# A change to a kernel

A Trainium2 kernel in raw Bass. Each change is traced through the code before it is run; then its result is given, and at the end why.

## The inputs

From the reference program:

~~~python
D_MODEL = 1024
BATCH = 1
SEQ = 256
DEPTH = 2
N_MEM = 256
HEAD_DIM = 64
MIX_WIDTH = 3 * D_MODEL // 4
MIX_HEADS = MIX_WIDTH // HEAD_DIM
MEM_HEADS = 4
MEM_WIDTH = MEM_HEADS * HEAD_DIM
NSA_KV_GROUPS = 4
NSA_GROUP_SIZE = MIX_HEADS // NSA_KV_GROUPS
KV_WIDTH = NSA_KV_GROUPS * HEAD_DIM
CMP_BLOCK = 32
CMP_STRIDE = 16
CMP_HIDDEN = 2 * HEAD_DIM
SEL_BLOCK = 64
SEL_TOPN = 16
WINDOW = 512
NSA_Q_BLOCK = 64
FORCE_SCORE = 1.0e4
NSA_IN = MIX_WIDTH + 6 * KV_WIDTH + 3 * MIX_HEADS + MEM_WIDTH
DECAY_LORA = 64
ICLR_LORA = 64
GATE_LORA = 160
RW_SHIFT = 3 * MIX_WIDTH + DECAY_LORA + ICLR_LORA + GATE_LORA
RW_IN = RW_SHIFT + MEM_WIDTH
GN_EPS = 64e-5
FFN_HIDDEN = -(-8 * D_MODEL // (3 * 256)) * 256
N_NSA = (DEPTH + 1) // 2
N_RWKV = DEPTH // 2
RMS_EPS = 1e-6
NEG_INF = -1e30
DEPTH_2 = 1
CHUNK = 128
N_SGU_GROUPS = 8
SGU_WIDTH = D_MODEL
SGU_GROUP_DIM = SGU_WIDTH // N_SGU_GROUPS
N_HEADS = 8
HEAD_DIM_2 = 128
ATTN_WIDTH = N_HEADS * HEAD_DIM_2
Q_BLOCK = 128
def setup_inputs(seed=0):
    out = dict(first_inputs(seed))
    for name, value in second_inputs(seed + 1).items():
        if name != "x":
            out[name + "_2"] = value
    return out
def setup_inputs(seed=0):
    import zlib
    import numpy as np
    out = dict(_drawn_inputs(seed))
    spreads = {}
    factors = {'norm_mem': 7.099,
     'rw_w2': 50.981,
     'rw_k_k': 24.576,
     'rw_lnx_b': 14.573,
     'nsa_gate_b': 3.416,
     'rw_a2': 3.084,
     'rw_k_a': 6.412,
     'rw_lnx_w': 7.101}
    for name, (base, spread) in spreads.items():
        noise = np.random.default_rng([zlib.crc32(name.encode()), seed]).standard_normal(out[name].shape)
        drawn = base * np.exp(spread * noise) if base else spread * noise
        out[name] = __import__('jax').numpy.asarray(drawn.astype(out[name].dtype))
    for name, factor in factors.items():
        out[name] = (out[name] * factor).astype(out[name].dtype)
    return out
~~~

## The kernel

This version passes the check below. Parts that the changes do not touch are left out, as marked.

~~~python
import math
from contextlib import ExitStack
import numpy as np
import concourse.bass as bass
from concourse import mybir
F32 = mybir.dt.float32
F32R = mybir.dt.float32r
ALU = mybir.AluOpType
ACT = mybir.ActivationFunctionType
AX = mybir.AxisListType
P = 128
D = 1024
S = 256
QT = S // P
KT = D // P
DH = 64
H = 12
G = 4
R = H // G
# ... lines 20 to 24 left out
CH = 64
NT = H * DH // P
# ... lines 27 to 40 left out
    c = 2 ** int(math.floor(math.log2(n)))
    s = pow2(c)
    if c < n:
        s = s + pow2(2 * c)[0::2][: n - c]
    return [float(np.float32(v)) for v in s]
SLOPES = alibi_slopes(H)
def head_of(p, i):
    gp, r = divmod(i, R)
    return (2 * gp + p) * R + r
def shape_constants():
    i = np.arange(P)[:, None]
    t = np.arange(P)[None, :]
    parts = {}
    parts["ident"] = (i == t)
    row, col = i % CH, np.arange(CH)[None, :]
    parts["wkv_mask"] = np.concatenate([row < col, row <= col], 1)
    for s in (1, 2, 4, 8, 16, 32):
        parts[f"merge{s}"] = (row // (2 * s) == col // (2 * s)) & (row % (2 * s) < s) & (col % (2 * s) >= s)
    parts["chunk_ident"] = row == col
    parts["head_ones"] = (i // DH) == (t // DH)
    heads_of = 2 * np.arange(NT)[None, :, None] + i[:, :, None] // DH
    parts["head_sel"] = (heads_of == np.arange(H)[None, None, :]).reshape(P, -1)
    parts["tri"] = i <= t
    parts["ones"] = np.ones((P, P))
    dist, causal = [], []
    for qt in range(QT):
        k = np.arange((qt + 1) * P)[None, :]
        d = (qt * P + i) - k
        dist.append(np.where(d >= 0, -d, NEG))
        causal.append(np.where(d >= 0, 0.0, NEG))
    parts["dist"] = np.concatenate(dist, 1)
    parts["causal"] = np.concatenate(causal, 1)
    parts["chunk_keep"] = np.broadcast_to((np.arange(S)[None, :] % CH) != 0, (P, S))
    end = np.arange(16)[None, :] * CMP_STRIDE + CMP_BLOCK - 1
    dist, mask = np.zeros((P, QT, 16)), np.zeros((P, QT, 16))
    for qt in range(QT):
        d = qt * P + i - end
        dist[:, qt] = np.where(d >= 0, -d, NEG)
        mask[:, qt] = (d >= 0) & (np.arange(16)[None, :] < NCMP)
    parts["cmp_dist"] = dist.reshape(P, -1)
    parts["cmp_mask"] = mask.reshape(P, -1)
    slopes = np.array([[[SLOPES[head_of(p, j)] for j in range(NT)]] * QT for p in range(2)])
    parts["slopes"] = np.broadcast_to(slopes.reshape(1, -1), (P, 2 * QT * NT))
    parts["q_scale"] = np.concatenate([np.repeat(DH ** -0.5 / slopes[p, 0:1], DH, 0) for p in range(2)], 0)
    parts["dup"] = np.concatenate([i == p * DH + t % DH for p in range(2)], 1)
    parts["head_back"] = (2 * np.arange(NT)[None, :, None] + t[:, None, :] // DH == i[:, :, None]).reshape(P, -1)
    at, cols = {}, 0
    for name, a in parts.items():
        at[name] = (cols, a.shape[1])
        cols += a.shape[1]
    return at, np.ascontiguousarray(np.concatenate([np.asarray(a, np.float32) for a in parts.values()], 1))
VEC = {}
for _n, _k in (("norm1", 16), ("norm_mem", 16), ("norm2", 16), ("mix_pre_g_2", 8), ("ffn_pre_g_2", 8),
               ("rw_w0", 6), ("rw_a0", 6), ("rw_k_k", 6), ("rw_k_a", 6), ("rw_r_k", 6),
               ("rw_lnx_w", 6), ("rw_lnx_b", 6), ("rw_mu", 20)):
    VEC[_n] = (sum(k for _, k in VEC.values()), _k)
MU_LAST = sum(k for _, k in VEC.values())
MU_TAIL = 32
def kernel_program(nc, T, out):
    ctx = ExitStack()
    with ctx:
        build(nc, T, out, ctx)
def build(nc, T, out, ctx):
    def sb(name, n):
        return ctx.enter_context(nc.sbuf_tensor(name, [P, n], F32))
    sems = {}
    def sem(name):
        if name not in sems:
            sems[name] = ctx.enter_context(nc.semaphore(name))
        return sems[name]
    CAT, cst_np = shape_constants()
    base = (nc.sbuf_base + 63) // 64 * 64
    fixed_at = [0]
    def place(name, n, at=None, dtype=F32):
        if at is None:
            column = fixed_at[0]
            fixed_at[0] += (n + 7) // 8 * 8
        else:
            column = SHARED + at
        assert base + 4 * (column + n) <= nc.sbuf_usable_end
# ... lines 121 to 133 stand in the diff
    vec = place("vec", P)
    cmp_w2 = place("cmp_w2", 2 * DH)
    kmem1 = place("kmem1", 2 * S)
    vmem1 = place("vmem1", QT * 256)
    qmem = place("qmem", 2 * S)
    sbuf_s = place("sbuf_s", 2 * 512)
    sbuf_p = place("sbuf_p", 2 * 512)
    sbuf_pt = place("sbuf_pt", 2 * 512)
    zshift = place("zshift", 2 * 2 * (S + 1))
    zdelta = place("zdelta", 2 * S)
    small = place("small", 512)
    row_scale = place("row_scale", S)
    diagonal = place("diagonal", 2 * P).rearrange("p (q t) -> p q t", q=QT)
    fixed_at[0] += (ACT_HI - fixed_at[0]) % LINE
    SHARED = fixed_at[0]
    ARENA = 28672
    arena = place("arena", ARENA, 0)
    W_HI, W_LO = 0, SPLITS * SLOT
    w_hi = place("w_hi", SPLITS * SLOT, W_HI, F32R)
    w_lo = place("w_lo", SPLITS * SLOT, W_LO, F32R)
    FREE = 2 * SPLITS * SLOT
    hT_hi = place("hT_hi", FT * S, FREE, F32R)
    hT_lo = place("hT_lo", FT * S, FREE + FT * S, F32R)
    HT_END = FREE + 2 * FT * S
    x_tm = x_res.rearrange("p (q c) -> p q c", q=QT)
# ... lines 159 to 169 stand in the diff
        return cst[0:rows, o:o + n]
    ident = C("ident")
    def V(name, i):
        if name == "block2":
            return gain2[:, i:i + 1]
        o, _ = VEC[name]
        return vec[:, o + i:o + i + 1]
    arena_at = [0]
    def take(n):
        a = arena[:, arena_at[0]:arena_at[0] + n]
        arena_at[0] += n
        assert arena_at[0] <= ARENA
        return a
    small_at = [0]
    def tiny(n):
        a = small[:, small_at[0]:small_at[0] + n]
        small_at[0] += n
        assert small_at[0] <= 512
        return a
    arena_at[0] = HT_END
    silu = take(2 * S).rearrange("p (b t) -> p b t", b=2)
    hidden = take(2 * S).rearrange("p (b t) -> p b t", b=2)
    L2_START = arena_at[0]
    arena_at[0] = FREE
    qT = take(NT * S).rearrange("p (i t) -> p i t", i=NT)
    kcvT = take(2 * 2 * S).rearrange("p (v g t) -> p v g t", v=2, g=2)
    kselT = take(2 * S).rearrange("p (g t) -> p g t", g=2)
    kwinT = take(2 * S).rearrange("p (g t) -> p g t", g=2)
    vsel = take(QT * 256).rearrange("p (q c) -> p q c", q=QT)
    vwin = take(QT * 256).rearrange("p (q c) -> p q c", q=QT)
    kmem0 = take(2 * S)
    vmem0 = take(QT * 256)
    blocks = take(2 * CMP_BLOCK // 2 * 4 * NCMP).rearrange("p (v l g n) -> p v l g n", v=2, l=CMP_BLOCK // 2, g=4)
    hid = take(2 * 4 * NCMP).rearrange("p (v n) -> p v n", v=2)
    kcb = take(2 * NCMP)
    vcb = take(256)
    s_cmp = take(2 * QT * NT * 16).rearrange("p (h q i n) -> p h q i n", h=2, q=QT, i=NT)
    p_cmpT = take(8 * 384).rearrange("p (u c) -> p u c", u=8)
    posT = take(64)
    pos_rows = take(P)
    vec_rows = take(P)
    gate_b = take(3 * H)
    arena_at[0] = MEM = (arena_at[0] + 7) // 8 * 8
    memory = take(2 * KT * S), take(2 * KT * S)
    cmp_w1 = memory[1].rearrange("p (v l e) -> p v l e", v=2, l=CMP_BLOCK // 2)
    gates = tiny(QT * 3 * H).rearrange("p (q c) -> p q c", q=QT)
    rsum = tiny(2 * 12).rearrange("p (u q) -> p u q", q=QT)
    nmax = tiny(2 * 12).rearrange("p (u q) -> p u q", q=QT)
    coef = tiny(2 * 12).rearrange("p (u q) -> p u q", q=QT)
    PAIRS = [("sel", i) for i in range(NT)] + [("win", i) for i in range(NT)] + [("mem0", i) for i in range(2)]
    pair_sum = tiny(4 * len(PAIRS)).rearrange("p (s h q) -> p s h q", h=2, q=QT)
    pair_max = tiny(4 * len(PAIRS)).rearrange("p (s h q) -> p s h q", h=2, q=QT)
    pair_coef = tiny(4 * len(PAIRS)).rearrange("p (s h q) -> p s h q", h=2, q=QT)
    ssq = tiny(2 * 10).rearrange("p (r q) -> p r q", q=QT)
    rms = tiny(2 * 10).rearrange("p (r q) -> p r q", q=QT)
    c_cmp = tiny(24)
    m_cmp = tiny(24)
    vecs2 = tiny(16)
    gain2 = tiny(8)
    row_total = tiny(2)
    half_sum = tiny(4).rearrange("p (q a) -> p q a", q=QT)
    mem_fm = tuple(tiles(place(f"mem_{part}", KT * S, MEM + m * KT * S, F32R)) for m, part in enumerate(("hi", "lo")))
    def heads_fm():
        return take(NT * S).rearrange("p (i t) -> p i t", i=NT)
    arena_at[0] = 0
    sc = [take(H * 4 * CH).rearrange("p (u b t) -> p u b t", u=H, b=4) for _ in range(2)]
    ems = [take(4 * CH).rearrange("p (u t) -> p u t", u=4) for _ in range(3)]
    cms = [take(4 * CH).rearrange("p (u t) -> p u t", u=4) for _ in range(3)]
    assert arena_at[0] <= FREE
    arena_at[0] = FREE
    ar = take(2 * NT * S).rearrange("p (b i t) -> p b i t", b=2, i=NT)
    kk, r_fm = ar[:, 0], ar[:, 1]
    b_fm = iclr = heads_fm()
    k_fm = kraw = heads_fm()
    v_fm = heads_fm()
    g_fm = heads_fm()
    bonus = heads_fm()
    AFTER = arena_at[0]
    sg, csum, e_in = heads_fm(), heads_fm(), heads_fm()
    lora = take(3 * S).rearrange("p (i t) -> p i t", i=3)
    cross = take(QT * 256).rearrange("p (q c) -> p q c", q=QT)
    knorm = take(S)
    assert arena_at[0] <= ARENA - 4 * H * DH
    e_neg = rows_tm[:, 0:NT * S].rearrange("p (i t) -> p i t", i=NT)
    arena_at[0] = AFTER
# ... lines 255 to 261 stand in the diff
    y_fm = rows_tm[:, 0:NT * S].rearrange("p (i t) -> p i t", i=NT)
    u_tm = sbuf_p[:, 0:H * DH]
    state = sbuf_pt[:, 0:2 * NT * DH].rearrange("p (b i v) -> p b i v", b=2, i=NT)
    zt = arena[:, AFTER:AFTER + NT * S].rearrange("p (i t) -> p i t", i=NT)
    kk_sq = bonus
    mix_fm = zt
    arena_at[0] = ARENA - 4 * H * DH
    head_back = take(H * DH)
    rw_wa2 = take(H * DH)
    rw_g2 = take(2 * H * DH)
    VEC_DMAS, SMALL_DMAS = len(VEC) + 1, 4
    arena_at[0] = L2_START
    gains = take(4 * D).rearrange("p (g c) -> p g c", g=4)
    GAIN = {"final_norm": 0, "sgu_norm_g_2": 1, "mix_post_g_2": 2, "ffn_post_g_2": 3}
    u_g = take(QT * D).rearrange("p (q c) -> p q c", q=QT)
    v_a = take(QT * D)
    ws_raw = v_a[:, 0:NFH * P].rearrange("p (g t) -> p g t", g=NFH)
    v_a = v_a.rearrange("p (q c) -> p q c", q=QT)
    arena_at[0] = FREE
    q2, k2 = tiles(take(KT * S)), tiles(take(KT * S))
    logf = take(16).rearrange("p (q h) -> p q h", q=QT)
    tmpf = take(48).rearrange("p (a q h) -> p a q h", a=3, q=QT)
    ccum = take(S)
    sel = take(NFH * P).rearrange("p (h t) -> p h t", h=NFH)
    sga = take(QT * D).rearrange("p (q c) -> p q c", q=QT)
    sgb = take(QT * D).rearrange("p (q c) -> p q c", q=QT)
    v_n = take(QT * D).rearrange("p (q c) -> p q c", q=QT)
    assert arena_at[0] <= L2_START
    scaled = zshift[:, 0:1024].rearrange("p (b t) -> p b t", b=2)
    wsT = zshift[:, 0:NFH * P].rearrange("p (g t) -> p g t", g=NFH)
    narrow = zdelta[:, 0:S]
    bn = tiny(24)
    mv = tiny(8)
    b_forget = tiny(8)
    bank = [ctx.enter_context(nc.psum_tensor(f"bank{i}", [P, 512], F32)) for i in range(8)]
    number, uses, slots = {}, {}, []
    turn_of, fills, lower = [0, 0], [0] * 8, [3]
    def unit(name, banks=1, slot=None, upper=False, at=None):
        number[name] = len(number)
        uses[name] = []
        for n in range(banks):
            if at is not None:
                uses[name].append((at + n, fills[at + n]))
                fills[at + n] += 1
                continue
            b = 4 + turn_of[1] % 4 if upper else turn_of[0] % lower[0]
            turn_of[upper] += 1
            uses[name].append((b, fills[b]))
            fills[b] += 1
        if slot:
            slots.append((name, slot))
    def align():
        turn_of[0] += -turn_of[0] % 4
    def cols(w, a, b):
        return w[:, a:b].rearrange("(k p) n -> p k n", p=P)
    def slot_cols(w, a, b):
        return lambda dst: [(dst[:, 0:KT * (b - a)].rearrange("p (k n) -> p k n", k=KT), cols(w, a, b))]
    def slot_rows(w, j):
        return lambda dst: [(dst.rearrange("p (k n) -> p k n", k=2),
                             w[2 * j * P:(2 * j + 2) * P, :].rearrange("(k p) n -> p k n", p=P))]
    def slot_pair(wa, a, wb, b):
        return lambda dst: [
            (dst.rearrange("p (k n) -> p k n", k=KT)[:, :, 0:P], cols(wa, a, a + P)),
            (dst.rearrange("p (k n) -> p k n", k=KT)[:, :, P:2 * P], cols(wb, b, b + P))]
    def slot_q(w, j):
        def loads(dst):
            d = dst.rearrange("p (k n) -> p k n", k=KT)
            for a in range(2):
                for p in range(2):
                    h = head_of(p, 2 * j + a)
                    yield (d[:, :, a * P + p * DH:a * P + (p + 1) * DH], cols(w, h * DH, (h + 1) * DH))
        return loads
    def ffn_units(tag, wa, a0, wb, b0, wo):
        for j in range(FT):
            unit(f"{tag}_in{j}", 1, slot_pair(wa, a0 + j * P, wb, b0 + j * P))
            if j == 0:
                unit(f"scale_{tag}", upper=True)
        for j in range(FT // 2):
            unit(f"{tag}_out{j}", 4 if j == 0 else 0, slot_rows(wo, j), upper=True)
        align()
    nsa = T["nsa_w_in"][0]
    MW = H * DH
# ... lines 344 to 347 left out
    proj |= {"gl": slot_cols(nsa, GL, GL + 3 * H), "qm0": slot_cols(nsa, GL + 3 * H, GL + 3 * H + 256)}
# ... lines 349 to 365 left out
    ffn_units("f0", T["w_ffn_in"][0], 0, T["w_ffn_in"][0], FFN, T["w_ffn_out"][0])
# ... lines 367 to 436 left out
    ffn_units("f1", T["w_ffn_in"][1], 0, T["w_ffn_in"][1], FFN, T["w_ffn_out"][1])
# ... lines 438 to 463 left out
    ffn_units("f2", T["w_gate_2"][0], 0, T["w_up_2"][0], 0, T["w_down_2"][0])
    SCALES = ["f0", "z", "f1", "b", "f2"]
# ... lines 466 to 475 left out
    width |= {"gl": KT * 3 * H, "sf": KT * NFH, "z10": KT * P}
# ... lines 477 to 492 left out
        b, before = uses[name][i]
# ... lines 494 to 502 left out
        b, before = uses[name][i]
# ... lines 504 to 507 left out
    hid_base = {"f0": 0, "f1": FT, "f2": 2 * FT}
# ... lines 509 to 556 left out
    def _(sp):
# ... lines 558 to 561 left out
        for n, (name, loads) in enumerate(slots):
            if n >= RING:
                sp.wait_ge(sem("lo_ready"), PIECES * (n - RING + 1))
            if name == "f0_in4":
                sp.wait_ge(*filled("f0_in0"))
                for dst, src in ((head_back[0:H, :], cst_d[0:H, CONSTANTS:]), (rw_wa2[0:DH, :], T["rw_w2"][0]), (rw_wa2[DH:P, :], T["rw_a2"][0]),
# ... lines 568 to 592 left out
    def _(pool):
# ... lines 594 to 604 left out
        for pr in PR:
            pool.wait_ge(*evacuated(f"sc{pr}_2_1"))
            for li, s in enumerate(MERGES):
                for gi in range(3):
# ... lines 609 to 612 left out
                    pool.tensor_tensor(
                        cms[gi], sc[pr][:, gi * 4:(gi + 1) * 4, 0, :],
                        C(f"merge{s}").unsqueeze(1).to_broadcast((P, 4, CH)), ALU.mult).then_inc(tick(own, "merge_part"), 1)
    @block.tensor
    def _(pe):
# ... lines 618 to 630 left out
        def fm_unit(name, act, half=None):
            if half != 1:
                begin(name)
            n = width[name] // KT
            w = split(name, KT)
            for c in range(0, n, P):
                if half is not None and half != c // P:
                    continue
                for k in range(KT):
                    if c == 0:
                        tile_ready(k)
                        if k % (KT // PIECES) == 0:
                            piece(name, k // (KT // PIECES))
                    ins = product(bank_of(name)[0:min(n, P), c * 2:c * 2 + S], [a[:, k, c:min(c + P, n)] for a in w],
                                  [a[:, k, :] for a in act], k == 0, k == KT - 1)
            if half != 0:
                ins.then_inc(unit_done, 1)
        def tm_unit(name, act, half=None):
            if half != 1:
                begin(name)
            n = width[name] // KT
            w = split(name, KT)
            for qt in range(QT):
                if half is not None and half != qt:
                    continue
                for k in range(KT):
                    if qt == 0:
                        tile_ready(k)
                        if k % (KT // PIECES) == 0:
                            piece(name, k // (KT // PIECES))
                    ins = product(bank_of(name)[:, qt * 256:qt * 256 + n],
                                  [a[:, k, qt * P:(qt + 1) * P] for a in act], [a[:, k, :] for a in w],
                                  k == 0, k == KT - 1)
# ... lines 664 to 731 left out
        def tile_ready(k):
            if expected[0] is not None and k % 2 == 0:
                pe.wait_ge(sem("fm_lo"), expected[0] + k // 2 + 1)
                if k == KT - 2:
                    expected[0] = None
        def all_ready():
            for k in range(0, KT, 2):
# ... lines 739 to 785 left out
        def ffn(tag):
            for j in range(FT):
                fm_unit(f"{tag}_in{j}", fm_of[tag])
# ... lines 789 to 792 left out
        def wkv():
            half = [slice(q * CH, (q + 1) * CH) for q in range(2)]
# ... lines 795 to 803 left out
            def chunk_scores(pr):
                for j in range(3):
                    begin(f"sc{pr}_{j}_0"), begin(f"sc{pr}_{j}_1")
                    for a in range(2):
                        i = 2 * j + a
                        for q in range(2):
                            tok = slice((2 * pr + q) * CH, (2 * pr + q + 1) * CH)
# ... lines 811 to 817 left out
            def first_sums(pr):
# ... lines 819 to 827 left out
                for gi in range(3):
# ... lines 829 to 831 left out
                    for a in range(4):
                        for q in range(2):
                            ins = pe.matmul(bank_of(name)[half[q], a * CH:(a + 1) * CH], tt[pr][half[q], 4 * gi + a, :],
                                            C("chunk_ident")[half[q], :], start=True, stop=True)
                    ins.then_inc(unit_done, 1)
            def merge_left(pr, li):
                s = MERGES[li]
                for gi in range(3):
# ... lines 840 to 846 left out
                    for a in range(4):
                        for q in range(2):
                            ins = pe.matmul(bank_of(name)[half[q], a * CH:(a + 1) * CH], cms[gi][half[q], a, :],
                                            tms[gi][half[q], a, :], start=True, stop=True)
                    ins.then_inc(unit_done, 1)
            def merge_right(pr, li):
                s = MERGES[li]
                for gi in range(3):
# ... lines 855 to 857 left out
                    for turned in range(2 if s < 32 else 1):
                        for a in range(4):
                            for q in range(2):
                                e, t = ems[gi][half[q], a, :], tt[pr][half[q], 4 * gi + a, :]
                                left, right = (t, e) if turned else (e, t)
                                ins = pe.matmul(bank_of(name)[half[q], (4 * turned + a) * CH:(4 * turned + a + 1) * CH],
                                                left, right, start=True, stop=True)
                    ins.then_inc(unit_done, 1)
            def state_sums(c):
# ... lines 867 to 871 left out
                for i in range(NT):
                    for p in range(2):
                        ins = pe.matmul(bank_of(f"z{c}c", p)[half[c % 2], i * DH:(i + 1) * DH],
                                        ar[half[p], 0, i, c * CH:(c + 1) * CH], state[half[p], c % 2, i, :],
                                        start=True, stop=True)
                ins.then_inc(unit_done, 1)
            def chunk_rows(c):
# ... lines 879 to 882 left out
                for p in range(2):
                    begin(f"u{c}c_{p}")
                    pe.wait_ge(*evacuated(f"z{c}c" if c else f"y00_{p}", p if c else 0))
                    for i in range(NT):
                        u = p * NT + i
                        ins = pe.matmul(bank_of(f"u{c}c_{p}")[rq, i * DH:(i + 1) * DH], tt[pr][rq, u, :],
# ... lines 889 to 907 left out
                if c:
                    pe.wait_ge(sem("out_part"), 2 * c)
                    for i in range(NT):
                        for p in range(2):
                            ins = pe.matmul(bank_of(f"o{c}c")[half[p], i * DH:(i + 1) * DH], state[half[p], c % 2, i, :],
                                            ar[half[p], 1, i, c * CH:(c + 1) * CH], start=False, stop=False)
# ... lines 914 to 1057 left out
        def fill(s, half):
            name = FILL[s]
            act = mem_fm if name in MEM_UNITS else fm
            (tm_unit if name in ("vw", "vmem0", "vmem1") else fm_unit)(name, act, half)
        def small_units(s):
            if s == 0:
                turn_narrow("gl", 3 * H)
# ... lines 1065 to 1091 left out
        fm_unit("q0", fm)
        pe.wait_ge(sem("pos_in"), 64)
        pe.transpose(bank[3][:, 0:80], pos_rows[0:80, :], ident[0:80, 0:80]).then_inc(sem("table_full"), 1)
        fm_unit("q1", fm)
        to_fm("tm_ready", 2)
        fm_unit("ks", fm), tm_unit("vs", fm), fm_unit("gl", fm)
# ... lines 1098 to 1100 left out
        for j in range(4):
            row_unit("wo0_", j, 4, fm_of["wo0"])
        residual_to_fm(4, lambda i: evacuated("wo0_0", i))
        ffn("f0")
        residual_to_fm(0, lambda i: evacuated("f0_out0", i))
        def head_sums(name, src, ready, step):
            begin(name)
            for i in range(NT):
                pe.wait_ge(sem(ready), 1 + step * (i // 2))
                ins = pe.matmul(bank_of(name)[0:H, 0:S], C("head_sel")[:, i * H:(i + 1) * H], src[:, i, :],
                                start=(i == 0), stop=(i == NT - 1))
            ins.then_inc(unit_done, 1)
        def head_spread(tag, src):
            for j in range(3):
                begin(f"{tag}_{j}")
                for a in range(2):
                    i = 2 * j + a
                    ins = pe.matmul(bank_of(f"{tag}_{j}")[:, a * S:(a + 1) * S],
                                    head_back[0:H, i * P:(i + 1) * P], src[0:H, :], start=True, stop=True)
# ... lines 1120 to 1146 left out
        def z_with_memory(step):
            fm_unit(("z0", "z1", "z2", "z6", "z7", "z8")[step], fm)
# ... lines 1149 to 1155 left out
        fm_unit("z9", fm)
        spread_scale("z")
        fm_unit("z10", fm)
        fm_unit("qm1", fm)
        fm_unit("z3", fm)
        decay_and_rate()
        fm_unit("z4", fm)
        fm_unit("z5", fm)
# ... lines 1164 to 1183 left out
        for j in range(4):
            if j < 3:
                pe.wait_ge(sem("mix1_lo"), j + 1)
            row_unit("wo1_", j, 4, fm_of["wo1"])
        residual_to_fm(4, lambda i: evacuated("wo1_0", i))
        ffn("f1")
        residual_to_fm(0, lambda i: evacuated("f1_out0", i))
        for j in range(4):
            tm_unit(f"sv{j}", fm)
# ... lines 1193 to 1200 left out
        fm_unit("sf", fm)
        for name in ("fq", "fk"):
            for j in range(4):
                fm_unit(f"{name}{j}", fm)
                if name == "fq" and j == 0:
                    turn_narrow("sf", NFH)
        for j in range(4):
            tm_unit(f"fv{j}", fm)
# ... lines 1209 to 1230 left out
        for m, name in enumerate(FOX_FILL):
# ... lines 1232 to 1234 left out
            tm_unit(name, fm)
# ... lines 1236 to 1241 left out
        tm_unit("gb2", fm), tm_unit("gb3", fm)
        to_fm("tm_ready", 3, 1)
        fm_ready()
        for j in range(4):
            row_unit("wo2_", j, 4, fm_of["wo2"])
        residual_to_fm(4, lambda i: (sem("post_added"), i + 1))
        ffn("f2")
    @block.scalar
    def _(act):
# ... lines 1251 to 1275 left out
        smalls = [
            (cmp_w2[:, 0:DH], T["nsa_cmp_w2"][0, 0]), (cmp_w2[:, DH:2 * DH], T["nsa_cmp_w2"][0, 1]),
            (gate_b, T["nsa_gate_b"].to_broadcast((P, 3 * H))),
# ... lines 1279 to 1281 left out
        assert o == 0
# ... lines 1283 to 1300 left out
        def split_to(end):
            while split_at[0] < end:
# ... lines 1303 to 1309 left out
                if new in MEM_UNITS:
                    w = w_hi[:, (m % SPLITS) * SLOT:(m % SPLITS + 1) * SLOT].rearrange("p (k n) -> p k n", k=KT)
                    raw = ring[:, r * SLOT:(r + 1) * SLOT].rearrange("p (k n) -> p k n", k=KT)
                    for k in range(KT):
                        ins = act.activation(w[:, k, :], raw[:, k, :], copy, scale=V("norm_mem", 8 * int(new[-1]) + k))
                        if k % (KT // PIECES) == KT // PIECES - 1:
                            ins.then_inc(tick(own, "hi_ready"), 1)
                    continue
                for lo, hi in pieces(new):
                    act.activation(w_hi[:, (m % SPLITS) * SLOT + lo:(m % SPLITS) * SLOT + hi],
                                   ring[:, r * SLOT + lo:r * SLOT + hi], copy).then_inc(tick(own, "hi_ready"), 1)
# ... lines 1321 to 1445 left out
        from_banks([(fm, lambda k: ("norm1", k))])
# ... lines 1447 to 1458 left out
        evac("gl", narrow[0:3 * H], src=bank_of("gl")[0:3 * H, 0:S])
# ... lines 1460 to 1467 left out
        from_banks([(fm_of["wo0"], None)])
        rows_ahead("wo0")
        act.wait_ge(*evacuated("wo0_0", 1))
        squares(2, x_tm)
        from_banks([(fm_of["f0"], lambda k: ("norm2", k))])
        ahead("wo0_3")
        root(2)
        ffn("f0", 0)
        act.wait_ge(*evacuated("f0_out0", 1))
        squares(3, x_tm)
        from_banks([(fm, lambda k: ("norm1", 8 + k))], 0)
# ... lines 1479 to 1481 left out
        def z_with_memory(step):
            ahead(("z0", "z1", "z2", "z6", "z7", "z8")[step])
            if step == 0:
                evac("kn", knorm[0:H, :], ACT.Sqrt, src=bank_of("kn")[0:H, 0:S])
# ... lines 1486 to 1512 left out
        act.activation(fm_of["wo1"][0][:, 6:8, :], two("crT"), copy).then_inc(tick(own, "cross_hi"), 1)
        def act_hop(hop, c):
            rq = slice((c % 2) * CH, (c % 2 + 1) * CH)
# ... lines 1516 to 1518 left out
            if hop == "late":
                evac(f"o{c}c", y_fm[:, :, c * CH:(c + 1) * CH], src=bank_of(f"o{c}c")[:, 0:384].rearrange("p (i t) -> p i t", i=NT))
# ... lines 1521 to 1524 left out
        for pr in PR:
            for p in range(2):
                evac(f"y0{pr}_{p}", y0[pr][:, p * 384:(p + 1) * 384], src=bank_of(f"y0{pr}_{p}")[:, 0:384])
            for gi in range(3):
                evac(f"ti{pr}_1_{gi}", flat(tms[gi]), src=bank_of(f"ti{pr}_1_{gi}")[:, 0:4 * CH])
            for s in MERGES:
                for gi in range(3):
                    evac(f"e{pr}_{s}_{gi}", flat(ems[gi]), src=bank_of(f"e{pr}_{s}_{gi}")[:, 0:4 * CH])
# ... lines 1533 to 1545 left out
        act.activation(narrow[0:H, :], narrow[0:H, :], ACT.Sqrt).then_inc(tick(own, "gstd_ready"), 1)
        for j in range(3):
            act.wait_ge(sem("mix1_ready"), j + 1)
            act.activation(fm_of["wo1"][0][:, 2 * j:2 * j + 2, :], mix_fm[:, 2 * j:2 * j + 2, :], copy).then_inc(tick(own, "mix1_hi"), 1)
        rows_ahead("wo1")
        act.wait_ge(*evacuated("wo1_0", 1))
        squares(4, x_tm)
        from_banks([(fm_of["f1"], lambda k: ("norm2", 8 + k))])
        ahead("wo1_3")
        root(4)
        ffn("f1", FT)
# ... lines 1557 to 1559 left out
        from_banks([(fm, lambda k: ("block2", k))], 0)
# ... lines 1561 to 1605 left out
        from_banks([(fm_of["wo2"], None)])
        rows_ahead("wo2")
# ... lines 1608 to 1610 left out
        from_banks([(fm_of["f2"], lambda k: ("ffn_pre_g_2", k))])
        ahead("wo2_3")
        root(8)
        ffn("f2", 2 * FT)
        post_squares(1, "f2_out0", f"f2_out{FT // 2 - 1}")
    @block.vector
    def _(dve):
# ... lines 1618 to 1669 left out
        def from_banks(outs, base=4):
            e = fm_event[0]
            fm_event[0] += 1
            for j in range(4):
                dve.wait_ge(sem("fm_hi"), 4 * e + j + 1)
                for k in (2 * j, 2 * j + 1):
                    for dst, gain in outs:
                        b = bank[base + j][:, (k % 2) * S:(k % 2 + 1) * S]
                        hi = dst[0][:, k, :].bitcast(F32)
                        if gain is None:
                            ins = dve.tensor_tensor(dst[1][:, k, :], b, hi, ALU.subtract)
                        else:
                            ins = dve.scalar_tensor_tensor(out=dst[1][:, k, :], in0=b, scalar=V(*gain(k)), in1=hi,
# ... lines 1683 to 1687 left out
        def split_to(end):
            while split_at[0] < end:
# ... lines 1690 to 1693 left out
                if new in MEM_UNITS:
                    wh, wl = [w[:, (m % SPLITS) * SLOT:(m % SPLITS + 1) * SLOT].rearrange("p (k n) -> p k n", k=KT) for w in (w_hi, w_lo)]
                    raw = ring[:, r * SLOT:(r + 1) * SLOT].rearrange("p (k n) -> p k n", k=KT)
                    for k in range(KT):
                        if k % (KT // PIECES) == 0:
                            dve.wait_ge(sem("hi_ready"), PIECES * m + k // (KT // PIECES) + 1)
                        ins = dve.scalar_tensor_tensor(out=wl[:, k, :], in0=raw[:, k, :], scalar=V("norm_mem", 8 * int(new[-1]) + k),
                                                       in1=wh[:, k, :].bitcast(F32), op0=ALU.mult, op1=ALU.subtract)
                        if k % (KT // PIECES) == KT // PIECES - 1:
                            ins.then_inc(tick(own, "lo_ready"), 1)
                    continue
                for i, (lo, hi) in enumerate(pieces(new)):
                    dve.wait_ge(sem("hi_ready"), PIECES * m + i + 1)
                    c = slice((m % SPLITS) * SLOT + lo, (m % SPLITS) * SLOT + hi)
                    dve.tensor_tensor(w_lo[:, c], ring[:, r * SLOT + lo:r * SLOT + hi], w_hi[:, c].bitcast(F32),
# ... lines 1709 to 1800 left out
        from_banks([(fm, lambda k: ("norm1", k))])
# ... lines 1802 to 1878 left out
        def compressed_probabilities():
# ... lines 1880 to 1890 left out
            gc = gates[:, :, 0:H].rearrange("p q (g h r) -> p h q g r", g=2, h=2)
# ... lines 1892 to 1907 left out
        def step_end(s):
            if s == 0:
# ... lines 1910 to 1912 left out
                dve.tensor_tensor(gates, two("glT")[:, :, 0:3 * H], gate_b.unsqueeze(1).to_broadcast((P, QT, 3 * H)),
# ... lines 1914 to 1938 left out
        dve.tensor_tensor(gain2, vecs2[:, 8:16], vec[:, VEC["mix_pre_g_2"][0]:VEC["mix_pre_g_2"][0] + KT], ALU.mult).then_inc(tick(own, "gain2_ready"), 1)
# ... lines 1940 to 1954 left out
        from_banks([(fm_of["wo0"], None)])
        rows_ahead("wo0")
        residual("wo0_0", "wo0_3")
        from_banks([(fm_of["f0"], lambda k: ("norm2", k))])
# ... lines 1959 to 1962 left out
        ffn("f0", 0)
        residual("f0_out0", f"f0_out{FT // 2 - 1}")
        from_banks([(fm, lambda k: ("norm1", 8 + k))], 0)
# ... lines 1966 to 1998 left out
        def z_with_memory(step):
            mix(("z0", "z1", "z2", "z6", "z7", "z8")[step])
            if step == 0:
# ... lines 2002 to 2008 left out
                dve.tensor_scalar(knorm[0:H, :], knorm[0:H, :], 1e-12, None, ALU.max).then_inc(tick(own), 1)
                dve.wait_ge(*last(own))
                dve.reciprocal(knorm[0:H, :], knorm[0:H, :]).then_inc(tick(own, "knorm_ready"), 1)
# ... lines 2012 to 2029 left out
            if step == 4:
                dve.tensor_tensor(flat(r_fm), flat(r_fm), flat(e_in), ALU.mult).then_inc(tick(own, "wkv_ready"), 1)
                dve.tensor_copy(p_end, e_in.rearrange("p i (c t) -> p i c t", t=CH)[:, :, :, CH - 1]).then_inc(tick(own), 1)
# ... lines 2033 to 2058 left out
        dve.tensor_tensor(fm_of["wo1"][1][:, 6:8, :], two("crT"), fm_of["wo1"][0][:, 6:8, :].bitcast(F32),
                          ALU.subtract).then_inc(freed(own, "crT"), 1)
        wmask = C("wkv_mask").unsqueeze(1).to_broadcast((P, 4, 2 * CH))
        def dve_hop(hop, c):
            rq = slice((c % 2) * CH, (c % 2 + 1) * CH)
# ... lines 2064 to 2081 left out
        for pr in PR:
# ... lines 2083 to 2089 left out
            for gi in range(3):
                us = slice(4 * gi, 4 * gi + 4)
                dve.tensor_tensor(tt[pr][:, us, :], sc[pr][:, us, 0, :],
                                  C("merge1").unsqueeze(1).to_broadcast((P, 4, CH)), ALU.mult).then_inc(tick(own), 1)
                dve.wait_ge(*last(own))
                dve.tensor_tensor(tt[pr][:, us, :], tt[pr][:, us, :],
                                  C("chunk_ident").unsqueeze(1).to_broadcast((P, 4, CH)), ALU.add).then_inc(tick(own, "tt_init"), 1)
        for pr in PR:
            for s in MERGES:
                if pr and ("e", s) in CHAIN_SLOTS:
                    dve_hop(*CHAIN_SLOTS["e", s])
                for gi in range(3):
# ... lines 2102 to 2107 left out
                    dve.tensor_tensor(tt[pr][:, us, :], v4[:, 0], tt[pr][:, us, :], ALU.add).then_inc(freed(own, name), 1)
# ... lines 2109 to 2120 left out
        dve.tensor_scalar(narrow[0:H, :], bank_of("gv")[0:H, 0:S], 1.0 / DH, GN_EPS,
                          ALU.mult, ALU.add).then_inc(freed(own, "gv"), 1)
        dve.wait_ge(sem("gstd_ready"), 1)
        dve.reciprocal(narrow[0:H, :], narrow[0:H, :]).then_inc(tick(own, "rstd_ready"), 1)
# ... lines 2125 to 2136 left out
        for j in range(3):
            dve.wait_ge(sem("mix1_hi"), j + 1)
            ts = slice(2 * j, 2 * j + 2)
            dve.tensor_tensor(fm_of["wo1"][1][:, ts, :], mix_fm[:, ts, :], fm_of["wo1"][0][:, ts, :].bitcast(F32),
                              ALU.subtract).then_inc(tick(own, "mix1_lo"), 1)
        split_to(split_no["wo1_1"] + 1)
        rows_ahead("wo1")
        residual("wo1_0", "wo1_3")
        from_banks([(fm_of["f1"], lambda k: ("norm2", 8 + k))])
# ... lines 2146 to 2149 left out
        ffn("f1", FT)
        residual("f1_out0", f"f1_out{FT // 2 - 1}")
        from_banks([(fm, lambda k: ("block2", k))], 0)
# ... lines 2153 to 2274 left out
        from_banks([(fm_of["wo2"], None)])
        rows_ahead("wo2")
        post_norm(0, "wo2_0", "mix_post_g_2", x_tm, x_tm)
        from_banks([(fm_of["f2"], lambda k: ("ffn_pre_g_2", k))])
# ... lines 2279 to 2282 left out
        ffn("f2", 2 * FT)
# ... lines 2284 to 2290 left out
def kernel(**inputs):
# ... lines 2292 to 2297 left out
    for name in INPUTS:
        a = _np.ascontiguousarray(inputs[name])
        arrays[f"in_{name}"] = a
        tensors[name] = nc.dram_tensor(f"in_{name}", a.shape, _mybir.dt.from_np(a.dtype), kind="ExternalInput").ap()
# ... lines 2302 to 2308 left out
~~~

## The check

Each version is built for the chip and then run in the instruction-level simulator with its race detector on. The run must end, and the outputs must be finite and agree with the reference within bounds. A version can fail by a data race, a semaphore race, a deadlock, NaN or inf, wrong values, a read of memory that it has not written, or a refusal by the build. The simulator fills memory that was never written with NaN and refuses most reads of bytes that still belong to an earlier tile.

## Change 1, to the kernel above

~~~diff
--- before.py
+++ after.py
@@ -121,13 +121,10 @@
         return nc.alloc_sbuf_tensor_at(name, [P, n], dtype, offset=base + 4 * column)[:, :]
     ring = place("ring", RING * SLOT)
     x_res = place("x_res", QT * D)
-    LINE = 128
-    ROOM = LINE // 2
+    LINE, ROOM, MIX1_HOME = 128, 64, 48
     ACT_HI = fixed_at[0]
-    act_hi = place("act_hi", KT * S + ROOM, dtype=F32R)
-    ACT_LO = fixed_at[0]
-    act_lo = place("act_lo", KT * S + ROOM, dtype=F32R)
-    assert (ACT_LO - ACT_HI) % LINE == ROOM
+    act_pair = place("act_pair", 2 * KT * S + ROOM, dtype=F32R)
+    ACT_LO = ACT_HI + KT * S
     rows_tm = place("rows_tm", QT * D)
     CONSTANTS = CAT["head_back"][0]
     cst = place("cst", CONSTANTS)
@@ -159,11 +156,10 @@
     tm = rows_tm.rearrange("p (q c) -> p q c", q=QT)
     def tiles(a):
         return a.rearrange("p (k t) -> p k t", t=S)
-    def home(hi, lo):
-        return (tiles(act_hi[:, hi:hi + KT * S]), tiles(act_lo[:, lo:lo + KT * S]))
-    fm = home(0, ROOM)
-    fm_of = {"wo0": home(0, ROOM), "f0": home(0, ROOM), "wo1": home(16, 16), "f1": home(ROOM, 0),
-             "wo2": home(8, 8), "f2": home(32, 32)}
+    def home(shift):
+        return tuple(tiles(act_pair[:, i * KT * S + shift:(i + 1) * KT * S + shift]) for i in range(2))
+    fm = home(16)
+    fm_of = {"wo0": home(0), "f0": home(8), "wo1": home(MIX1_HOME), "f1": home(32), "wo2": home(32), "f2": home(ROOM)}
     hT = (tiles(hT_hi), tiles(hT_lo))
     def C(name, rows=P):
         o, n = CAT[name]
@@ -255,7 +251,7 @@
     kbv_tm = [take(3 * H * DH).rearrange("p (w c) -> p w c", w=3) for _ in range(2)]
     y0 = [sbuf_s[:, 0:H * DH], take(H * DH)]
     assert arena_at[0] <= AFTER + 3 * NT * S + 3 * S
-    tt = place("tt", 2 * H * CH, ACT_LO - SHARED).rearrange("p (r u t) -> p r u t", r=2, u=H)
+    tt = place("tt", 2 * H * CH, ACT_LO + MIX1_HOME - SHARED).rearrange("p (r u t) -> p r u t", r=2, u=H)
     tt = [tt[:, pr] for pr in range(2)]
     tms = [zshift[:, gi * 4 * CH:(gi + 1) * 4 * CH].rearrange("p (u t) -> p u t", u=4) for gi in range(3)]
     p_end = tiny(NT * 4).rearrange("p (i c) -> p i c", i=NT)
~~~

### Trace

1. The diff, hunk by hunk.
 - Hunk 1 replaces `act_hi` and `act_lo` (each `KT * S + ROOM` = 2048 + 64 = 2112 columns) by one `act_pair` of `2 * KT * S + ROOM` = 4160 columns. `ACT_LO` becomes `ACT_HI + 2048`. `MIX1_HOME = 48` is new, and the assertion about LINE is gone.
 - Hunk 2 makes `home(shift)` return hi at pair columns [shift, 2048+shift) and lo at [2048+shift, 4096+shift). Shifts: fm 16, wo0 0, f0 8, wo1 48, f1 32, wo2 32, f2 64.
 - Hunk 3 moves `tt` (2·12·64 = 1536 columns) from `ACT_LO` to `ACT_LO + 48`.
 - No semaphore, PSUM bank or instruction changes.

2. Bounds. The largest shift is ROOM = 64, so f2's lo ends at 4096 + 64 = 4160, exactly the width of `act_pair`. Each slice has 2048 columns, so `tiles` still splits it into 8 tiles of 256. `tt` occupies pair columns 2048+48 = 2096 to 3632, inside the pair. The following tensor, `rows_tm`, starts at pair column 4160, a multiple of 8, so no rounding gap is involved and nothing reaches it.

3. Does the shared area move so that space runs out? The old pair took 4224 columns and the new takes 4160, 64 fewer. `fixed_at[0] += (ACT_HI - fixed_at[0]) % LINE` rounds up to ACT_HI's residue modulo 128. `ACT_HI` itself is unchanged, so SHARED stays or falls by 128 and never grows. The arena therefore cannot overflow `sbuf_usable_end` where it did not before. `place` with `at` computes `SHARED + at`, so `ACT_LO + 48 - SHARED` gives absolute column ACT_LO + 48 whatever SHARED is. The negative `at` is harmless.

4. Operands. Offsets 0, 8, 16, 32, 48 and 64 columns are multiples of 4 bytes, and the Trainium skill's SBUF page asks only that an operand start at a multiple of its element size. `act_pair` is F32R like both old tensors, and `.bitcast(F32)` at the readers works on the same kind of view. `tt` is an F32 alias over F32R bytes, as earlier.

5. Within one home, can hi and lo overlap? Hi ends at 2048+shift and lo begins there. PE reads tile k after `pe.wait_ge(sem("fm_lo"), expected[0] + k // 2 + 1)` while ACT and DVE fill later tiles. For fm: tile 0 hi is [16,272), tile 3 [784,1040), tile 7 [1808,2064); tile 0 lo is [2064,2320), tile 7 lo [3856,4112). All are disjoint, so the pipelined filling meets no shared bytes.

6. The new hazard is across homes: hi of a larger shift now overlaps lo tile 0 of a smaller shift, and lo of a smaller shift overlaps hi tile 7 of a larger. Take wo0 (0) to f0 (8). ACT writes f0 hi tile 7 at [1800,2056), touching [2048,2056) of wo0's lo tile 0. That lo was written by DVE and read by the wo0 row units. PE issues `row_unit("wo0_", ...)` for all j, then `residual_to_fm(4, ...)`, whose transposes fill the banks that `from_banks` consumes. By the Trainium skill's TensorE page matmuls complete in program order, so a transpose result visible to ACT implies the wo0 reads are over. PE in turn consumed the DVE write through fm_lo. The order holds by transitivity.

7. Opposite direction: fm (16) to wo0 (0). DVE writes wo0 lo tile 0 at [2048,2304), touching fm hi tile 7 up to 2064. DVE first does `dve.wait_ge(sem("fm_hi"), 4 * e + j + 1)`, which ACT raises after its own wait on PE's bank. The full body of that ACT wait is left out, but hi tile j at the same moment overwrote old hi tiles already, so the needed order is the same one: all old reads done before j = 0 writes. The new wo0 lo tile 0 write comes later than that. Likewise f1 (32) to fm (16): lo tile 0 [2064,2320) against f1 hi tile 7 [1824,2080), with `residual_to_fm(0, lambda i: evacuated("f1_out0", i))` behind `ffn("f1")`.

8. wo2 (32) after fm (16): hi tile 7 reaches 2080, over fm lo tile 0 from 2064. The last fm readers are `tm_unit("gb2", fm), tm_unit("gb3", fm)`, followed by `to_fm("tm_ready", 3, 1)`. Whether some transposes precede gb2 is in left-out lines. If they did and ACT wrote on them, hi tile 0 would already collide with fm's hi tile 0 in either layout. Tile 7, the only new crossing, is the last one written. Then wo2 to f2 (64): hi tile 7 at [1856,2112) crosses wo2 lo tile 0 [2080,2336); `residual_to_fm(4, lambda i: (sem("post_added"), i + 1))` stands between.

9. The piecewise one is wo1. ACT writes `fm_of["wo1"][0][:, 6:8, :]` at 48+1536 = 1584 to 2096, before `tt` is filled, and the bytes must survive while `tt` is live. Does its tail [2048,2096) meet `tt`? With `tt` at the old ACT_LO + 0 = 2048 it would, by 48 columns. The new placement starts at 2096, so they abut. DVE writes `fm_of["wo1"][1][:, 6:8, :]` at 2096+1536 = 3632 to 4144, and `tt` ends at 3632. They abut again.

10. Is that early write safe against fm? Hi 6:8 now covers fm hi tiles 6 and 7 (from 1552 to 2064) and fm lo tile 0 over [2064,2096). The last printed fm readers before it are `fm_unit("z4", fm)`, `fm_unit("z5", fm)` and the `fm_unit(("z0", "z1", "z2", "z6", "z7", "z8")[step], fm)` of `z_with_memory`. In each column group k = 0 is read before k = 6 and 7, so an order that covers tiles 6 and 7 of hi also covers tile 0 of lo. The old layout demanded the first; the crT wait itself is left out. `tt` now touches fm lo tiles 0 to 6 ([2096,3632)), formerly tiles 0 to 5; its writes follow the `sc` units, which PE runs after z8.

11. The remaining wo1 tiles. Hi 0 to 5 lie at [48,1584), clear of `tt`. Lo 0 to 5 are [2096,3632), precisely `tt`. They are written after `dve.wait_ge(sem("mix1_hi"), j + 1)`, ACT's step after `mix1_ready`, which depends on the normalised outputs of all chunks. The last `tt` read is the `u{c}c` matmul for c = 3, which those outputs need. The previous layout had the same overlap shifted by 16 columns, and every tile 0 to 5 was under `tt` there too.

12. Other aliases. The printed `place` calls with `at` are the arena, w_hi/w_lo, hT, mem_fm and tt; only tt points into the pair. Uses of `act_hi` or `act_lo` in unprinted lines cannot be seen; none is printed outside the diff. The dropped assertion guarded a residue of 64 modulo 128, and no printed access depends on that residue.

13. Weighing. No fault was found. The riskiest new access is ACT's write of wo1 hi tiles 6:8 ending at pair column 2096, next to `tt`; the line `ACT_LO + MIX1_HOME - SHARED` closes it. Second is the hi/lo crossing between successive homes, closed by PE order through the transposes. The forecast is a pass, with leftover doubt in unprinted lines.

Verdict before the run: it passes the check (chance of passing: 89 in 100).

### Result

The version passed the check. It also gave the right result on a Trainium2 chip.

## Why change 1 passed

A near version read memory that it had not written, or went out of bounds:

~~~text
RuntimeError: Attempt to read data for sbuf tensor act_pair_51 (id: 8) accessed memory that's potentially conflicting with
  - tt_74 (line 121, 
~~~

From that version to this one:

~~~diff
--- before.py
+++ after.py
@@ -122,5 +122,5 @@
     ring = place("ring", RING * SLOT)
     x_res = place("x_res", QT * D)
-    LINE, ROOM = 128, 64
+    LINE, ROOM, MIX1_HOME = 128, 64, 48
     ACT_HI = fixed_at[0]
     act_pair = place("act_pair", 2 * KT * S + ROOM, dtype=F32R)
@@ -160,5 +160,5 @@
         return tuple(tiles(act_pair[:, i * KT * S + shift:(i + 1) * KT * S + shift]) for i in range(2))
     fm = home(16)
-    fm_of = {"wo0": home(0), "f0": home(8), "wo1": home(48), "f1": home(32), "wo2": home(32), "f2": home(ROOM)}
+    fm_of = {"wo0": home(0), "f0": home(8), "wo1": home(MIX1_HOME), "f1": home(32), "wo2": home(32), "f2": home(ROOM)}
     hT = (tiles(hT_hi), tiles(hT_lo))
     def C(name, rows=P):
@@ -252,5 +252,5 @@
     y0 = [sbuf_s[:, 0:H * DH], take(H * DH)]
     assert arena_at[0] <= AFTER + 3 * NT * S + 3 * S
-    tt = place("tt", 2 * H * CH, ACT_LO - SHARED).rearrange("p (r u t) -> p r u t", r=2, u=H)
+    tt = place("tt", 2 * H * CH, ACT_LO + MIX1_HOME - SHARED).rearrange("p (r u t) -> p r u t", r=2, u=H)
     tt = [tt[:, pr] for pr in range(2)]
     tms = [zshift[:, gi * 4 * CH:(gi + 1) * 4 * CH].rearrange("p (u t) -> p u t", u=4) for gi in range(3)]
~~~

In this version `fm_of["wo1"]` is `home(MIX1_HOME)`, so its hi half spans pair columns 48 to 2096. ACT writes `fm_of["wo1"][0][:, 6:8, :]` early, at 1584 to 2096. DVE then fills `tt`, and the `wo1` products read those hi tiles only after the chunk recurrence, so the bytes must survive all of it. `ACT_LO + MIX1_HOME - SHARED` starts `tt` at 2096 and ends it at 3632. That is where DVE's equally early write of lo tiles 6:8 begins (3632 to 4144). Both ends abut, and only lo tiles 0 to 5, written late, lie under `tt`.

The near version already had `home(48)` but kept `tt` at `ACT_LO`, column 2048. The last 48 columns of hi tile 7 lay under `tt`. Its message names exactly that pair, a read of `act_pair` conflicting with `tt`; the reading instruction is not named, likely a `wo1` product on hi tile 7.

The deciding rule comes from the code and the message: data written before `tt` and read after it must lie outside `tt`. In the kernel before the change, `act_hi` was a separate tensor that ended before `ACT_LO`, which protected hi tile 7. Crossings between successive homes rest on reads finished before the refill.

The trace in hindsight. The forecast was right. Step 9 decided it: it computed the 48-column overlap that `tt` at 2048 would have, which the near run shows, and both abutments, at 2096 and 3632.

Step 11 has one false statement: "every tile 0 to 5 was under `tt` there too". In the old `act_lo`, `wo1` lo tiles 0 to 5 were columns 16 to 1552 and `tt` was 0 to 1536, so the last 16 columns of tile 5 lay outside. The verdict is unaffected.

Steps 7, 8 and 10 rested partly on left-out waits, and step 11's last reader of `tt` on partly printed chunk code. The passing run settles those doubts for the checker, and step 12's doubt about unprinted uses of `act_hi`; the correct chip result agrees.

To carry over. When two buffers are merged so that a shifted view crosses the old boundary, recompute in columns every alias placed at that boundary, and check that data written before the alias and read after it lies outside at both ends.
